# A change to a kernel

A Trainium2 kernel in raw Bass. Each change is traced through the code before it is run; then its result is given, and at the end why.

## The inputs

From the reference program:

~~~python
D_MODEL = 1024
BATCH = 1
SEQ = 256
DEPTH = 2
GRID_W = 64
HEAD_DIM = 64
N_HEADS_TOTAL = D_MODEL // HEAD_DIM
GROUP_HEADS = N_HEADS_TOTAL // 4
GROUP_KV_HEADS = GROUP_HEADS // 2
GQA_GROUP = GROUP_HEADS // GROUP_KV_HEADS
MIX_WIDTH = 4 * GROUP_HEADS * HEAD_DIM
ROPE_THETA = 10000.0
NORM_EPS = 1e-6
Q_BLOCK = 128
NEG_INF = -1e30
NA_WIN_ROWS = 8
NA_WIN_COLS = 16
MLA_Q_RANK = D_MODEL // 4
MLA_KV_RANK = D_MODEL // 8
MLA_NOPE = HEAD_DIM
MLA_ROPE = HEAD_DIM // 2
MLA_V = HEAD_DIM
SW_WINDOW = 128
D_FF = 2816
CONV_W = 3
SPLIT_SIZES = (
    GROUP_HEADS * HEAD_DIM, GROUP_HEADS * HEAD_DIM, GROUP_HEADS * HEAD_DIM,
    MLA_Q_RANK, MLA_KV_RANK, MLA_ROPE,
    GROUP_HEADS * HEAD_DIM, GROUP_KV_HEADS * HEAD_DIM, GROUP_KV_HEADS * HEAD_DIM,
    GROUP_HEADS * HEAD_DIM, GROUP_KV_HEADS * HEAD_DIM, GROUP_KV_HEADS * HEAD_DIM,
)
IN_COLS = sum(SPLIT_SIZES)
HEAD_DIM_2 = D_MODEL // 16
SB_HEADS = 6
ML_HEADS = 6
SG_GROUPS = 4
IN_WIDTH = sum(IN_SIZES)
def setup_inputs(seed=0):
    out = dict(first_inputs(seed))
    for name, value in second_inputs(seed + 1).items():
        if name != "x":
            out[name + "_2"] = value
    return out
def setup_inputs(seed=0):
    import zlib
    import numpy as np
    out = dict(_drawn_inputs(seed))
    spreads = {}
    factors = {'mla_q_gain': 2.866,
     'ax_q_gain': 3.139,
     'ax_k_gain': 3.065,
     'sw_sink': 8.0,
     'conv_b': 4.167,
     'norm1_g_2': 4.338,
     'sb_qn_g_2': 8.0,
     'sb_kn_g_2': 8.0,
     'ml_conv_b_2': 8.0,
     'ml_i_b_2': 64.0,
     'sg_vn_g_2': 8.0,
     'sg_b_2': 8.0,
     'out_g_2': 5.346,
     'norm2_g_2': 8.0}
    for name, (base, spread) in spreads.items():
        noise = np.random.default_rng([zlib.crc32(name.encode()), seed]).standard_normal(out[name].shape)
        drawn = base * np.exp(spread * noise) if base else spread * noise
        out[name] = jnp.asarray(drawn.astype(out[name].dtype))
    for name, factor in factors.items():
        out[name] = (out[name] * factor).astype(out[name].dtype)
    return out
~~~

## The kernel

This version passes the check below. Parts that the changes do not touch are left out, as marked.

~~~python
from collections import namedtuple
from contextlib import ExitStack
import numpy as np
import concourse.bass as bass
from concourse import mybir
F32 = mybir.dt.float32
F32R = mybir.dt.float32r
BF16 = mybir.dt.bfloat16
U32 = mybir.dt.uint32
ALU = mybir.AluOpType
ACT = mybir.ActivationFunctionType
AX = mybir.AxisListType.X
P = 128
T = 256
NT = T // P
D = 1024
# ... lines 17 to 28 left out
NF = FF // P
# ... lines 30 to 52 left out
def build(nc, a, out, dbg=None, blocks=(1, 2)):
    with ExitStack() as ctx:
        sb = lambda name, shape, dt=F32: ctx.enter_context(nc.sbuf_tensor(name, shape, dt))
        X = sb("X", [P, NT, D])
        CON = sb("CON", [P, NCONST])
        ZERO = sb("ZERO", [P, 512], BF16)
# ... lines 59 to 64 left out
        ARENA = sb("ARENA", [P, ARENA_N + 2 * KD * T])
        part_tensors = {}
        bank = [ctx.enter_context(nc.psum_tensor(f"bank{i}", [P, 512], F32)) for i in range(8)]
# ... lines 68 to 71 left out
        def S(name):
            if name not in semaphores:
                semaphores[name] = nc.alloc_semaphore(name)
                numbers_used.add(semaphores[name].num)
            return semaphores[name]
# ... lines 77 to 93 left out
        def shaped(at, *shape):
            n = int(np.prod(shape))
            ap = arena(at, n)
            strides = [int(np.prod(shape[i + 1:])) for i in range(len(shape))]
            return view(ap, *zip(strides, shape))
# ... lines 99 to 111 left out
        def pool_rstd(pool, ss, scale, n):
            nc.gpsimd.tensor_scalar(ss, ss, scale, EPS, ALU.mult, ALU.add)
# ... lines 114 to 117 left out
        def norm_to_ht(tag, l, which, xn_at, junk_at, extra_loads=None, raw=None):
            xn = shaped(xn_at, NT, D)
            junk = shaped(junk_at, NT, D)
            ss = STAT[:, 0:NT]
            def gain(k):
                return GAINS[:, which, l, k:k + 1]
            with nc.Block() as b:
# ... lines 125 to 129 left out
                def _(act):
                    for t in range(NT):
                        nc.scalar.activation(junk[:, t, :], X[:, t, :], ACT.Square,
                                             accum_out=ss[:, t:t + 1]).then_inc(S(tag + "_squares"), 1)
                    for k in range(KD):
                        act.wait_ge(S(tag + "_turned"), k + 1)
                        if raw is not None and k % 2 == 0:
                            nc.scalar.mul(raw[:, k, :], bank[k][:, 0:T], gain(k))
                        nc.scalar.mul(HT_HI[:, k, :], bank[k][:, 0:T], gain(k)).then_inc(S(tag + "_hi"), 1)
# ... lines 139 to 144 left out
                def _(dve):
                    for t in range(NT):
                        dve.wait_ge(S(tag + "_rstd"), t + 1)
                        nc.vector.tensor_scalar(xn[:, t, :], X[:, t, :], ss[:, t:t + 1], None, ALU.mult
                                                ).then_inc(S(tag + "_xn"), 1)
                    for k in range(KD):
                        dve.wait_ge(S(tag + "_hi"), k + 1)
                        if raw is not None and k % 2 == 1:
                            nc.vector.tensor_scalar(raw[:, k, :], bank[k][:, 0:T], gain(k), None, ALU.mult)
                        nc.vector.scalar_tensor_tensor(HT_LO[:, k, :], bank[k][:, 0:T], gain(k), HT_HI[:, k, :],
                                                       ALU.mult, ALU.subtract)
                @b.tensor
                def _(pe):
                    turn_all(pe, tag, xn)
# ... lines 159 to 205 left out
                        linear_load(sp, tag, w_view, raw_at, chunks, q)
                @b.scalar
                def _(act):
                    for n in range(n_units):
                        c, k = n // KD, n % KD
                        if k % 2 == 0:
                            act.wait_ge(S(f"{tag}_w_loaded{n // 2 % PIECES}"), 16 * (n // 2 // PIECES + 1))
                        if n >= UNITS:
                            act.wait_ge(S(tag + "_used"), n - UNITS + 1)
                        nc.scalar.copy(unit(n)[0], raw(n)).then_inc(S(tag + "_hi"), 1)
                        if k == 3 and c >= 1:
                            empty(act, nc.scalar.copy, "act", c - 1)
                    empty(act, nc.scalar.copy, "act", len(chunks) - 1)
                @b.vector
                def _(dve):
                    for n in range(n_units):
                        c, k = n // KD, n % KD
                        dve.wait_ge(S(tag + "_hi"), n + 1)
                        nc.vector.tensor_tensor(unit(n)[1], raw(n), unit(n)[0], ALU.subtract
                                                ).then_inc(S(tag + "_lo"), 1)
                        if k == 3 and c >= 1:
                            empty(dve, nc.vector.tensor_copy, "dve", c - 1)
                    empty(dve, nc.vector.tensor_copy, "dve", len(chunks) - 1)
                    if extra_dve:
                        extra_dve(dve)
                @b.tensor
                def _(pe):
                    for n in range(n_units):
                        c, k = n // KD, n % KD
                        kind, n0, w, d0 = chunks[c]
                        pe.wait_ge(S(tag + "_lo"), n + 1)
                        hi, lo = unit(n)
                        for m, (cc, i) in enumerate(fills):
                            if cc != c:
                                continue
                            if k == 0 and m >= 8:
                                pe.wait_ge(S(f"{tag}_taken_{('act', 'dve')[m % 2]}"), (m - 8) // 2 + 1)
                            tok = slice(i * P, (i + 1) * P)
                            if kind == "rows":
                                last = mm3(bank[m % 8][:, 0:w], HT_HI[:, k, tok], HT_LO[:, k, tok], hi, lo,
                                           k == 0, k == KD - 1)
                            else:
                                last = mm3(bank[m % 8][:, 0:T], hi[:, tok], lo[:, tok], HT_HI[:, k, :],
                                           HT_LO[:, k, :], k == 0, k == KD - 1)
                        last.then_inc(S(tag + "_used"), 1)
        def add_normed(tag, m, gain, gain_sem, junk, last_x_store=None):
            ss = STAT[:, 0:NT]
            with nc.Block() as b:
                @b.scalar
                def _(act):
                    for t in range(NT):
                        nc.scalar.activation(junk[:, t, :], m[:, t, :], ACT.Square,
                                             accum_out=ss[:, t:t + 1]).then_inc(S(tag + "_squares"), 1)
                @b.gpsimd
                def _(pool):
                    pool.wait_ge(S(tag + "_squares"), NT)
                    pool_rstd(pool, ss, 1.0 / D, NT).then_inc(S(tag + "_rstd"), 1)
                @b.vector
                def _(dve):
                    dve.wait_ge(S(tag + "_rstd"), 1)
                    dve.wait_ge(S(gain_sem), 16)
                    for t in range(NT):
                        nc.vector.scalar_tensor_tensor(m[:, t, :], m[:, t, :], ss[:, t:t + 1], gain,
                                                       ALU.mult, ALU.mult)
                    dve.drain()
                    nc.vector.tensor_tensor(X[:, :, :], X[:, :, :], m[:, :, :], ALU.add)
        def rope(dve, x1, x2, y1, y2, cos, sin, t1, t2):
            tt = nc.vector.tensor_tensor
            dve.drain()
            tt(t1, x1, cos, ALU.mult)
            tt(t2, x2, sin, ALU.mult)
            dve.drain()
            tt(y1, t1, t2, ALU.subtract)
            dve.drain()
            tt(t1, x2, cos, ALU.mult)
            tt(t2, x1, sin, ALU.mult)
            dve.drain()
# ... lines 283 to 289 stand in the diff
                for t in range(NT):
# ... lines 291 to 297 stand in the diff
                    pool.wait_ge(S(tag + "_squares"), 2 * t + 2)
                    nc.gpsimd.tensor_scalar(rstd[:, t:t + 1], ss[:, 2 * t:2 * t + 1], ss[:, 2 * t + 1:2 * t + 2], EPS,
                                            ALU.add, ALU.add)
                    pool.drain()
                    nc.gpsimd.tensor_tensor(rstd[:, t:t + 1], rstd[:, t:t + 1], HALF[:, 0:1], ALU.pow
                                            ).then_inc(S(tag + "_rstd"), 1)
            def dve(dve):
                dve.wait_ge(*done)
                dve.wait_ge(S(gain_sem), 16)
                for t in range(NT):
                    for n in (1, 0):
                        if n == 0:
                            dve.wait_ge(S(tag + "_squares"), 2 * t + 1)
                        cols = slice(n * 512, (n + 1) * 512)
                        nc.vector.tensor_tensor(mg[:, t, cols], out_bank[t][n][:, :], gain[:, cols], ALU.mult
                                                ).then_inc(S(tag + "_scaled"), 1)
                dve.drain()
                for t in range(NT):
                    dve.wait_ge(S(tag + "_rstd"), t + 1)
                    nc.vector.scalar_tensor_tensor(X[:, t, :], mg[:, t, :], rstd[:, t:t + 1], X[:, t, :],
                                                   ALU.mult, ALU.add).then_inc(S(tag + "_x"), 1)
            def banks_read(pe):
                pe.wait_ge(S(tag + "_squares"), 2 * NT)
                pe.wait_ge(S(tag + "_scaled"), 2 * NT)
            return stage(act=act, pool=pool, dve=dve, banks_read=banks_read)
        def pre_norm(tag, x_ready, l, which, xn, banks_read=None):
            ss = STAT[:, 120:122]
            def gain(k):
                return GAINS[:, which, l, k:k + 1]
            def act_squares(act):
                for t in range(NT):
                    act.wait_ge(*x_ready(t))
                    nc.scalar.activation(xn[:, t, :], X[:, t, :], ACT.Square, scale=D ** -0.5,
                                         accum_out=ss[:, t:t + 1]).then_inc(S(tag + "_squares"), 1)
            def act_high(act):
                for k in range(KD):
                    act.wait_ge(S(tag + "_turned"), k + 1)
                    nc.scalar.mul(HT_HI[:, k, :], bank[(k + 4) % 8][:, 0:T], gain(k)).then_inc(S(tag + "_hi"), 1)
            def pool(pool):
                for t in range(NT):
                    pool.wait_ge(S(tag + "_squares"), t + 1)
                    nc.gpsimd.tensor_scalar(ss[:, t:t + 1], ss[:, t:t + 1], EPS, None, ALU.add)
                    pool.drain()
                    nc.gpsimd.tensor_tensor(ss[:, t:t + 1], ss[:, t:t + 1], HALF[:, 0:1], ALU.pow
                                            ).then_inc(S(tag + "_rstd"), 1)
            def dve_scale(dve):
                for t in range(NT):
                    dve.wait_ge(S(tag + "_rstd"), t + 1)
                    nc.vector.tensor_scalar(xn[:, t, :], X[:, t, :], ss[:, t:t + 1], None, ALU.mult
                                            ).then_inc(S(tag + "_xn"), 1)
            def dve_low(dve):
                for k in range(KD):
                    dve.wait_ge(S(tag + "_hi"), k + 1)
                    nc.vector.scalar_tensor_tensor(HT_LO[:, k, :], bank[(k + 4) % 8][:, 0:T], gain(k), HT_HI[:, k, :],
                                                   ALU.mult, ALU.subtract).then_inc(S(tag + "_lo"), 1)
            def pe(pe):
                for t in range(NT):
                    pe.wait_ge(S(tag + "_xn"), t + 1)
                    for k in range(KD):
                        if banks_read and t == 0 and k == 4:
                            banks_read(pe)
                        last = nc.tensor.transpose(bank[(k + 4) % 8][:, t * P:(t + 1) * P],
                                                   xn[:, t, k * P:(k + 1) * P], ident)
                        if t == NT - 1:
                            last.then_inc(S(tag + "_turned"), 1)
            return stage(act_squares=act_squares, act_high=act_high, pool=pool, dve_scale=dve_scale, dve_low=dve_low,
                         pe=pe, ready=tag + "_lo")
        def row_linear(tag, w_view, raw_at, unit_at, chunks, first_bank, ring, x_low=None, dst_of=None):
            n_units = KD * len(chunks)
            fills = [(c, t) for c in range(len(chunks)) for t in range(NT)]
            def width(n):
                return chunks[n // KD][1]
            def unit(n):
                u = parts(unit_at + (n % UNITS) * UNIT_N, UNIT_N)
                return u[:, 0:width(n)], u[:, 512:512 + width(n)]
            def raw(n):
                return arena(raw_at + (n // 2 % PIECES) * PIECE_N + (n % 2) * 512, width(n))
            def out_bank(m):
# ... lines 376 to 385 left out
            def empty(eng, copy, who, c):
# ... lines 387 to 390 left out
                copy(dst_of(fills[m][1], *chunks[c]), out_bank(m)[:, 0:chunks[c][1]]
# ... lines 392 to 415 left out
            def pe(pe):
                for n in range(n_units):
# ... lines 418 to 422 left out
                    for m, (cc, t) in enumerate(fills):
# ... lines 424 to 428 left out
                        last = mm3(out_bank(m)[:, 0:width(n)], HT_HI[:, k, tok], HT_LO[:, k, tok], hi, lo,
                                   k == 0, k == KD - 1)
                    last.then_inc(S(tag + "_used"), 1)
            return stage(load=load, act=act, dve=dve, pe=pe, n_units=n_units, pieces=n_units // 2,
                         out_bank=[[out_bank(2 * c + t) for c in range(len(chunks))] for t in range(NT)],
                         done=(S(tag + "_used"), n_units), raw_free=(S(tag + "_lo"), n_units))
        def gated_ffn(tag, l, at, x_low):
# ... lines 436 to 473 left out
            def pe(pe):
# ... lines 475 to 497 left out
                for y in range(4):
                    nc.tensor.matmul(bank[y][:, :], ZERO[:, 0:P], ZERO[:, :], start=True, stop=False,
# ... lines 500 to 523 left out
            def act(act, fill):
                def take_u(s, j, j0):
# ... lines 526 to 528 left out
                    for side in range(2):
                        w1 = conv[:, j0, 4 * side + 1:4 * side + 2]
                        b1 = conv[:, j0, 4 * side + 3:4 * side + 4]
                        last = nc.scalar.activation(cc[s][:, side, :], bank[4 + s][:, side * T:(side + 1) * T],
                                                    ACT.Identity, bias=b1, scale=w1)
# ... lines 534 to 571 left out
                dve_split_up(dve, 0, 1)
                dve_split_up(dve, 1, 2)
                dve_split_down(dve, 0, 1)
            def dve(dve, fill):
                def convolve(s, j, j0):
                    dve.wait_ge(s_("ubank_free"), j + 2)
                    for tap, to, frm in ((0, slice(1, T), slice(0, T - 1)), (2, slice(0, T - 1), slice(1, T))):
                        for side in range(2):
                            u, c = us[s][:, side, :], cc[s][:, side, :]
                            w = conv[:, j0, 4 * side + tap:4 * side + tap + 1]
                            last = nc.vector.scalar_tensor_tensor(c[:, to], u[:, frm], w, c[:, to],
                                                                  ALU.mult, ALU.add)
                        if tap == 0:
                            dve.drain()
                    last.then_inc(s_("conv_ready"), 1)
                def gated(s, j):
                    dve.wait_ge(s_("gelu_ready"), j)
                    nc.vector.tensor_tensor(ge[s], ge[s], cc[s][:, 1, :], ALU.mult)
                    dve.drain()
                    dve.wait_ge(s_("down_used"), j)
                    nc.vector.tensor_copy(g_hi[s], ge[s])
                    dve.drain()
                    nc.vector.tensor_tensor(g_lo[s], ge[s], g_hi[s], ALU.subtract).then_inc(s_("g_ready"), 1)
                    dve.drain()
                    dve.sem_inc(s_("us_free"), 1)
                dve.wait_ge(s_("conv_loaded"), 16)
                with dve.Fori(0, NF // 2 - 1) as it:
                    for s in range(2):
                        convolve(s, it * 2 + (s + 1), it * 2 + s)
                        dve_split_up(dve, s, it * 2 + (s + 3))
                        gated(s, it * 2 + (s + 1))
                        dve_split_down(dve, 1 - s, it * 2 + (s + 2))
                convolve(0, NF - 1, NF - 2)
                gated(0, NF - 1)
                dve_split_down(dve, 1, NF)
                fill(dve, 0, 4)
                convolve(1, NF, NF - 1)
                gated(1, NF)
                fill(dve, 4, 8)
            return stage(sp_early=sp_early, sp_rest=sp_rest, pe_early=pe_early, pe=pe, act_early=act_early, act=act,
                         dve_early=dve_early, dve=dve, out_bank=[[bank[2 * t + n] for n in range(2)] for t in range(NT)],
                         done=(s_("down_used"), NF + 2))
        def first_layers():
            RING_AT, UNIT_AT = 0, PIECES * PIECE_N
            MIX_AT = UNIT_AT + UNITS * UNIT_N
            at = MIX_AT
            def take(n):
                nonlocal at
                at += n
                assert at <= EXTRA_AT, at
                return at - n
            z = shaped(take(NT * IN1), NT, IN1)
            bias_at = take(4 * NT * T)
            bias = shaped(bias_at, 4, NT, T)
            rot_c = shaped(take(NT * 6 * HD), NT, 6 * HD)
            rot_d = shaped(take(NT * 6 * HD), NT, 6 * HD)
            lat = shaped(take(NT * 384), NT, 384)
            latT = shaped(take(3 * T), 3, T)
            qb = shaped(take(NT * 384), NT, 384)
            kvb = shaped(take(NT * 512), NT, 512)
            kb = shaped(take(NT * 384), NT, 384)
            qkT_at = take(18 * T)
            qk_hi = view(parts(qkT_at, 18 * T), (T, 18), (1, T))
            qk_lo = view(parts(UNIT_AT, 18 * T), (T, 18), (1, T))
            mixed_at = take(NT * D)
            gains_at = take(8 + 4 + 384 + 4)
            w_uq = shaped(take(2 * 384), 2, 384)
            w_ukv = arena(take(512), 512)
            c_in_at = take(3 * NT * T)
            s_sb = shaped(c_in_at, 3, NT, T)
            p_sb = shaped(mixed_at, 3, NT, T)
            pT = shaped(take(2 * 2 * T), 2, 2, T)
            post_gain_at = take(2 * D)
            xn = shaped(take(NT * D), NT, D)
            mla_gain = arena(gains_at + 8, 3)
            ax_gain = arena(gains_at + 12, 384)
            sink = arena(gains_at + 396, 4)
# ... lines 649 to 655 stand in the diff
                                                                 for l in range(L)]
            lasting_numbers = [S(name).num for name in lasting]
            def clear_passing():
                nums = sorted(numbers_used.difference(lasting_numbers))
                assert nums == list(range(nums[0], nums[-1] + 1)), nums
                nc.all_engine_barrier(sems_to_clear=range(nums[0], nums[-1] + 1))
            in_linear, out_linear, ring = [], [], [0] * PIECES
            for l in range(L):
                in_linear.append(row_linear("in1", a["w_in"][l].rearrange("(k p) n -> p k n", p=P), RING_AT, UNIT_AT,
                                            in_chunks, 4, ring, x_low="pre_lo",
                                            dst_of=lambda t, n0, w: z[:, t, n0:n0 + w]))
                ring = [ring[q] + len(range(q, in_linear[l].pieces, PIECES)) for q in range(PIECES)]
                out_linear.append(row_linear("out1", a["w_out"][l].rearrange("(k p) n -> p k n", p=P), RING_AT, UNIT_AT,
                                             out_chunks, 0, ring))
                ring = [ring[q] + len(range(q, out_linear[l].pieces, PIECES)) for q in range(PIECES)]
            ffn = [gated_ffn("ffn", l, FFN_AT, "mid_lo") for l in range(L)]
            def load_params(sp, l):
                sp.dma_start(mla_gain, a["mla_gain"][l, :, :]).then_inc(S("prep_params"), 16)
                sp.dma_start(ax_gain, a["ax_gain"][l:l + 1, :].broadcast_to([P, 384])).then_inc(S("prep_params"), 16)
                sp.dma_start(w_uq, a["mla_w_uq"][l].rearrange("(k p) n -> p k n", p=P)).then_inc(S("prep_params"), 16)
                sp.dma_start(w_ukv, a["mla_w_ukv"][l, :, :]).then_inc(S("prep_params"), 16)
                sp.dma_start(sink, a["sw_sink"][l:l + 1, :].broadcast_to([P, 4])).then_inc(S("sink_loaded"), 16)
                sp.dma_start(mix_post, a["mix_post_gain"][l:l + 1, :].broadcast_to([P, D])
                             ).then_inc(S(f"mix_post_{l}"), 16)
                sp.dma_start(ffn_post, a["ffn_post_gain"][l:l + 1, :].broadcast_to([P, D])
                             ).then_inc(S(f"ffn_post_{l}"), 16)
                sp.dma_start(arena(bias_at, 4 * NT * T), a["rpb_rows"][l, :, :]).then_inc(S("rpb_loaded"), 16)
            def nothing(eng, n0, n1):
                pass
            def mix(l):
                ssB = STAT[:, 0:4]
                ssC = view(STAT[:, 16:28], (6, NT), (1, 6))
                sq = shaped(mixed_at, NT, 6 * HD)
                c_in = shaped(c_in_at, NT, 6 * HD)
                t1_at = mixed_at + 768
                t2_at = t1_at + 400
                groups = []
                for g in range(2):
                    groups.append((lambda t, g=g: z[:, t, A_Q + g * P:A_Q + (g + 1) * P], P))
                for g in range(2):
                    groups.append((lambda t, g=g: z[:, t, A_K + g * P:A_K + (g + 1) * P], P))
                for rot in (rot_d, rot_c):
                    for g in range(3):
                        groups.append((lambda t, g=g, rot=rot: rot[:, t, g * P:(g + 1) * P], P))
                for h in range(4):
                    groups.append((lambda t, h=h: qb[:, t, h * 96:(h + 1) * 96], 96))
                for h in range(4):
                    groups.append((lambda t, h=h: kb[:, t, h * 96:(h + 1) * 96], 96))
                READY = [0] * 4 + [1] * 3 + [2] * 3 + [3] * 8
                with nc.Block() as b:
                    @b.sync
                    def _(sp):
                        out_linear[l].load(sp, 0, PIECES)
                    @b.scalar
                    def _(act):
                        junk = shaped(mixed_at + 1600, 256)
                        for t in range(NT):
                            nc.scalar.activation(junk, z[:, t, B_CQ:B_CQ + 256], ACT.Square,
                                                 accum_out=ssB[:, t:t + 1])
                            act.drain()
                            nc.scalar.activation(junk[:, 0:128], z[:, t, B_CKV:B_CKV + 128], ACT.Square,
                                                 accum_out=ssB[:, 2 + t:3 + t])
                            act.drain()
                        act.sem_inc(S("lat_squares"), 1)
                        act.wait_ge(S("prep_params"), 64)
                        for i in range(3):
                            act.wait_ge(S("lat_turned"), i + 1)
                            nc.scalar.mul(latT[:, i, :], bank[i][:, 0:T], mla_gain[:, i:i + 1]
                                          ).then_inc(S("latT_ready"), 1)
                        for t in range(NT):
                            act.wait_ge(S("lat_up"), 2 * t + 1)
                            nc.scalar.copy(qb[:, t, :], bank[4 + t][:, 0:384])
                            act.wait_ge(S("lat_up"), 2 * t + 2)
                            nc.scalar.copy(kvb[:, t, :], bank[6 + t][:, :]).then_inc(S("up_ready"), 1)
                        for g, (_, n) in enumerate(groups):
                            act.wait_ge(S("qk_turned"), g + 1)
                            nc.scalar.copy(qk_hi[0:n, g, :], bank[g % 4][0:n, 0:T]).then_inc(S("qk_hi"), 1)
# ... lines 733 to 856 left out
                with nc.Block() as b:
# ... lines 858 to 905 left out
                            if kind in ("na", "sw"):
                                add = bias[:, i, :, :] if kind == "na" else const("mask_sw", (T, NT), (1, T))
                                nc.vector.scalar_tensor_tensor(s, frm, sc, add, ALU.mult, ALU.add
                                                               ).then_inc(S("att_scaled"), 1)
                            else:
                                nc.vector.tensor_scalar(s, frm, sc, None, ALU.mult).then_inc(S("att_scaled"), 1)
                            dve.drain()
                            last = nc.vector.tensor_reduce(nmax[:, h, :], s, AX, ALU.max, negate=True)
                            if kind == "sw":
                                dve.drain()
                                last = nc.vector.tensor_scalar(nmax[:, h, :], nmax[:, h, :], nsink[:, i:i + 1], None,
                                                               ALU.min)
                            last.then_inc(S("att_max"), 1)
                        def normalised(h):
                            kind, i = heads[h][0], heads[h][6]
                            dve.wait_ge(S("att_exp"), h + 1)
                            if kind == "sw":
                                nc.vector.tensor_tensor(sums[:, h, :], sums[:, h, :], sinke[:, i, :], ALU.add)
                                dve.drain()
                            nc.vector.reciprocal(sums[:, h, :], sums[:, h, :]).then_inc(S("att_recip"), 1)
                            dve.drain()
                            nc.vector.tensor_scalar(p_sb[:, h % 3, 0, :], p_sb[:, h % 3, 0, :], sums[:, h, 0:1], None,
                                                    ALU.mult).then_inc(S("att_probs"), 1)
                        def low_part(pair):
                            dve.wait_ge(S("att_hi"), pair + 1)
                            nc.vector.tensor_tensor(HT_LO[:, pair, :], bank[4 + pair % 2][:, 0:T], HT_HI[:, pair, :],
                                                    ALU.subtract).then_inc(S("att_lo"), 1)
                        dve.wait_ge(S("sink_loaded"), 16)
                        nc.vector.tensor_scalar(nsink, sink, -1.0, None, ALU.mult)
                        for h in range(3):
                            scaled(h)
                        normalised(0)
                        for h in range(NHD):
                            if h + 1 < NHD:
                                normalised(h + 1)
                            if h + 3 < NHD:
                                scaled(h + 3)
                            if h >= 2 and h % 2 == 0:
                                low_part(h // 2 - 1)
                        low_part(NHD // 2 - 1)
                    @b.gpsimd
                    def _(pool):
                        for h in range(NHD):
                            pool.wait_ge(S("att_recip"), h + 1)
                            nc.gpsimd.tensor_scalar(p_sb[:, h % 3, 1, :], p_sb[:, h % 3, 1, :], sums[:, h, 1:2], None,
                                                    ALU.mult).then_inc(S("att_probs_pool"), 1)
                    @b.scalar
                    def _(act):
                        def exps(h):
                            kind, i = heads[h][0], heads[h][6]
                            act.wait_ge(S("att_max"), h + 1)
                            if h >= 3:
                                act.wait_ge(S("att_turned"), h - 2)
                            if kind == "sw":
                                nc.scalar.activation(sinke[:, i, :], nmax[:, h, :], ACT.Exp, bias=sink[:, i:i + 1])
                            for t in range(NT):
                                last = nc.scalar.activation(p_sb[:, h % 3, t, :], s_sb[:, h % 3, t, :], ACT.Exp,
                                                            bias=nmax[:, h, t:t + 1], accum_out=sums[:, h, t:t + 1])
                            last.then_inc(S("att_exp"), 1)
                        def out_turned(h):
                            act.wait_ge(S("att_turned"), h + 1)
                            if h >= 2:
                                act.wait_ge(S("att_values"), h - 1)
                            nc.scalar.copy(pT[:, h % 2, :, :], view(bank[2 + h % 2][:, :], (T, 2), (1, T))
                                           ).then_inc(S("att_probsT"), 1)
                        def high_part(pair):
                            act.wait_ge(S("att_values"), 2 * pair + 2)
                            nc.scalar.copy(HT_HI[:, pair, :], bank[4 + pair % 2][:, 0:T]).then_inc(S("att_hi"), 1)
                        exps(0)
                        exps(1)
                        for h in range(NHD):
                            out_turned(h)
                            if h >= 2 and h % 2 == 0:
                                high_part(h // 2 - 1)
                            if h + 2 < NHD:
                                exps(h + 2)
# ... lines 982 to 991 stand in the diff
                                   after_ffn.banks_read)
                with nc.Block() as b:
                    @b.sync
                    def _(sp):
                        up_down.sp_early(sp)
                        sp.wait_ge(*out.raw_free)
                        if l + 1 < L:
                            following.load(sp, 0, PIECES)
# ... lines 1000 to 1005 stand in the diff
                    @b.gpsimd
                    def _(pool):
                        after_mix.pool(pool)
                        mid.pool(pool)
                        after_ffn.pool(pool)
                        if l + 1 < L:
                            pre.pool(pool)
                    @b.scalar
                    def _(act):
                        out.act(act, 0, out.n_units)
                        up_down.act_early(act)
                        after_mix.act(act)
                        mid.act_squares(act)
                        mid.act_high(act)
                        up_down.act(act, following.act if l + 1 < L else nothing)
                        after_ffn.act(act)
                        if l + 1 < L:
                            pre.act_squares(act)
                            pre.act_high(act)
                            following.act(act, 8, following.n_units)
                    @b.vector
                    def _(dve):
                        out.dve(dve, 0, out.n_units)
                        up_down.dve_early(dve)
                        after_mix.dve(dve)
                        mid.dve_scale(dve)
                        mid.dve_low(dve)
                        up_down.dve(dve, following.dve if l + 1 < L else nothing)
                        after_ffn.dve(dve)
                        if l + 1 < L:
                            pre.dve_scale(dve)
                            pre.dve_low(dve)
                            following.dve(dve, 8, following.n_units)
                    @b.tensor
# ... lines 1040 to 1048 stand in the diff
            pre = pre_norm("pre", lambda t: (S(f"x_loaded{t}"), 16), 0, 0, xn)
            with nc.Block() as b:
                @b.sync
                def _(sp):
                    for t in range(NT):
                        sp.dma_start(X[:, t, :], a["x"][0, t * P:(t + 1) * P, :]).then_inc(S(f"x_loaded{t}"), 16)
                    sp.dma_start(CON[:, :], a["consts"][:, :]).then_inc(S("consts_loaded"), 16)
                    sp.dma_start(GAINS[:, :, :, :], a["norm_gains"]).then_inc(S("gains_loaded"), 16)
                    first.load(sp, 0, PIECES)
                    sp.dma_start(ARENA[:, EXTRA_AT:EXTRA_AT + NCONST1], a["consts1"][:, :]
                                 ).then_inc(S("consts1_loaded"), 16)
                    load_params(sp, 0)
                    first.load(sp, PIECES, first.pieces)
                @b.gpsimd
                def _(pool):
                    nc.gpsimd.memset(HALF[:, :], -0.5)
                    pool.drain()
                    pre.pool(pool)
                @b.scalar
                def _(act):
                    pre.act_squares(act)
                    first.act(act, 0, 6)
                    act.wait_ge(S("gains_loaded"), 16)
                    pre.act_high(act)
                    first.act(act, 6, first.n_units)
                @b.vector
                def _(dve):
                    nc.vector.memset(ZERO[:, :], 0.0)
                    pre.dve_scale(dve)
                    first.dve(dve, 0, 6)
                    dve.wait_ge(S("gains_loaded"), 16)
                    pre.dve_low(dve)
                    first.dve(dve, 6, first.n_units)
                @b.tensor
                def _(pe):
                    pe.wait_ge(S("consts_loaded"), 16)
                    pre.pe(pe)
                    first.pe(pe)
            for l in range(L):
                mix(l)
                clear_passing()
                feed_forward(l)
        def second_layer(l):
            at = 0
            def take(n):
                nonlocal at
                at += n
                assert at <= EXTRA_AT, at
                return at - n
            z = shaped(take(NT * Z2), NT, Z2)
            RING_AT = take(PIECES * PIECE_N)
            UNIT_AT = take(UNITS * UNIT_N)
            qkc_at = take(6 * T)
            qkc = shaped(qkc_at, 6, T)
            qkm = shaped(take(6 * T), 6, T)
            sb_hi = view(parts(take(6 * T), 6 * T), (T, 6), (1, T))
            sb_lo = view(parts(qkc_at, 6 * T), (T, 6), (1, T))
            sq_at = take(NT * D)
            ycat = shaped(take(NT * D), NT, D)
            xn_at = take(4096)
            sgm = shaped(xn_at + NT * D, 6, T)
            work_at = xn_at
            vaug = shaped(take(NT * NH6 * 65), NT, NH6, 65)
            sgw = shaped(take(SGG * P), SGG, P)
            uv = shaped(take(NT * 512), NT, 512)
            og = shaped(take(NT * 384), NT, 384)
            sbg = arena(take(768), 768)
            svg = arena(take(256), 256)
            conv = shaped(take(32), 6, 5)
            ifb = arena(take(2), 2)
            sgb = arena(take(4), 4)
            row_at = take(8 * T)
            def row(i):
                return ARENA[0:NH6, row_at + i * T:row_at + (i + 1) * T]
            w_in = a["w_in_2"][l].rearrange("(k p) n -> p k n", p=P)
            w_out = a["w_out_2"][l].rearrange("(k p) n -> p k n", p=P)
            in_chunks = [("rows", 0, 512, 0), ("rows", 512, 512, 512), ("rows", 1024, 128, 1024),
# ... lines 1126 to 1153 left out
            with nc.Block() as b:
# ... lines 1155 to 1159 left out
                def _(act):
# ... lines 1161 to 1166 left out
                    nc.scalar.activation(row(2), row(2), ACT.Exp, scale=-1.0)
# ... lines 1168 to 1172 left out
                    nc.scalar.activation(row(6), row(6), ACT.Exp, scale=-1.0).then_inc(S("em_ready"), 1)
# ... lines 1174 to 1278 left out
            with nc.Block() as b:
# ... lines 1280 to 1419 left out
                def _(act):
                    def ml_weight(h):
# ... lines 1422 to 1424 left out
                        nc.scalar.activation(ml_wt[h % 2], ml_arg[h % 2], ACT.Exp, scale=-1.0
                                             ).then_inc(S("ml_weight"), 1)
                    for h in range(NH6):
# ... lines 1428 to 1430 left out
                        nc.scalar.activation(lg[h], lg[h], ACT.Exp, scale=-1.0)
# ... lines 1432 to 1436 left out
                    for h in range(NH6):
# ... lines 1438 to 1440 left out
                        nc.scalar.activation(sb_wt[h % 2], lg[h], ACT.Exp, scale=-1.0).then_inc(S("sb_weight"), 1)
# ... lines 1442 to 1445 left out
            with nc.Block() as b:
                def gain(k):
                    return GAINS[:, 4, l, k:k + 1]
                @b.scalar
                def _(act):
                    for t in range(NT):
                        nc.scalar.activation(sq16[:, t, :], ycat[:, t, :], ACT.Square).then_inc(S("y_squares"), 1)
                    for k in range(KD):
                        act.wait_ge(S("y_turned"), k + 1)
                        nc.scalar.mul(HT_HI[:, k, :], bank[k][:, 0:T], gain(k)).then_inc(S("y_hi"), 1)
                @b.vector
                def _(dve):
# ... lines 1458 to 1469 left out
                    for k in range(KD):
                        dve.wait_ge(S("y_hi"), k + 1)
                        nc.vector.scalar_tensor_tensor(HT_LO[:, k, :], bank[k][:, 0:T], gain(k), HT_HI[:, k, :],
# ... lines 1473 to 1491 left out
        def peer(l):
# ... lines 1493 to 1530 left out
            xn = shaped(xn_at, NT, D)
# ... lines 1532 to 1540 left out
            junk = shaped(5 * 2 * D, NT, D)
# ... lines 1542 to 1555 left out
            def run():
                with nc.Block() as b:
# ... lines 1558 to 1580 left out
                    def _(pe):
                        turn_all(pe, "peer", xn)
# ... lines 1583 to 1631 left out
                    def _(act):
# ... lines 1633 to 1651 left out
                        for t in range(NT):
                            nc.scalar.activation(junk[:, t, :], X[:, t, :], ACT.Square,
# ... lines 1654 to 1675 left out
                    def _(dve):
# ... lines 1677 to 1737 left out
                        def quad_dots(q):
                            for i in range(q * QUAD, (q + 1) * QUAD):
# ... lines 1740 to 1742 left out
                                last = v.tensor_tensor_reduce(u, u, xn[:, t, :], 1.0, 0.0, ALU.mult, ALU.add,
# ... lines 1744 to 1761 left out
                        for t in range(NT):
                            dve.wait_ge(S("peer_rstd"), t + 1)
                            v.scalar_tensor_tensor(xn[:, t, :], X[:, t, :], ss[:, t:t + 1], gain_row,
# ... lines 1765 to 1820 left out
    before = tok[:, :, None] < keys
# ... lines 1822 to 1888 left out
~~~

## The check

Each version is built for the chip and then run in the instruction-level simulator with its race detector on. The run must end, and the outputs must be finite and agree with the reference within bounds. A version can fail by a data race, a semaphore race, a deadlock, NaN or inf, wrong values, a read of memory that it has not written, or a refusal by the build. The simulator fills memory that was never written with NaN and refuses most reads of bytes that still belong to an earlier tile.

## Change 1, to the kernel above

~~~diff
--- before.py
+++ after.py
@@ -283,7 +283,10 @@
             return tt(y2, t1, t2, ALU.add)
         def stage(**programs):
             return namedtuple("Stage", programs)(**programs)
-        def post_norm(tag, done, out_bank, gain, gain_sem, mg, junk_bank):
+        def keep_busy(count):
+            for _ in range(count):
+                nc.tensor.matmul(bank[7][:, :], ZERO[:, 0:P], ZERO[:, :], start=True, stop=True)
+        def post_norm(tag, done, out_bank, gain, gain_sem, mg, junk):
             ss, rstd = STAT[:, 112:116], STAT[:, 116:118]
             def act(act):
                 act.wait_ge(*done)
@@ -291,7 +294,7 @@
                     for n in range(2):
                         if n == 1:
                             act.wait_ge(S(tag + "_scaled"), 2 * t + 1)
-                        nc.scalar.activation(junk_bank[t][n][:, :], out_bank[t][n][:, :], ACT.Square, scale=D ** -0.5,
+                        nc.scalar.activation(junk[:, 2 * t + n, :], out_bank[t][n][:, :], ACT.Square, scale=D ** -0.5,
                                              accum_out=ss[:, 2 * t + n:2 * t + n + 1]).then_inc(S(tag + "_squares"), 1)
             def pool(pool):
                 for t in range(NT):
@@ -649,7 +652,7 @@
             mix_post = arena(post_gain_at, D)
             ffn_post = arena(post_gain_at + D, D)
             FFN_AT = MIX_AT
-            junk_bank = [[bank[4 + 2 * t + n] for n in range(2)] for t in range(NT)]
+            junk = shaped(FFN_AT + 18432, 2 * NT, 512)
             in_chunks = [(n, min(512, IN1 - n)) for n in range(0, IN1, 512)]
             out_chunks = [(n, 512) for n in range(0, D, 512)]
             lasting = ["consts1_loaded"] + [f"w_loaded{q}" for q in range(PIECES)] + [f"{gain}_{l}" for gain in ("mix_post", "ffn_post")
@@ -982,10 +985,10 @@
                         high_part(NHD // 2 - 1)
             def feed_forward(l):
                 out, up_down = out_linear[l], ffn[l]
-                after_mix = post_norm("after_mix", out.done, out.out_bank, mix_post, f"mix_post_{l}", xn, junk_bank)
+                after_mix = post_norm("after_mix", out.done, out.out_bank, mix_post, f"mix_post_{l}", xn, junk)
                 mid = pre_norm("mid", lambda t: (S("after_mix_x"), t + 1), l, 1, xn, after_mix.banks_read)
                 after_ffn = post_norm("after_ffn", up_down.done, up_down.out_bank, ffn_post, f"ffn_post_{l}",
-                                      xn, junk_bank)
+                                      xn, junk)
                 if l + 1 < L:
                     following = in_linear[l + 1]
                     pre = pre_norm("pre", lambda t: (S("after_ffn_x"), t + 1), l + 1, 0, xn,
@@ -1000,6 +1003,7 @@
                         up_down.sp_rest(sp)
                         if l + 1 < L:
                             sp.wait_ge(S("after_ffn_scaled"), 2 * NT)
+                            sp.wait_ge(S("after_ffn_squares"), 2 * NT)
                             following.load(sp, PIECES, PIECES + 4)
                             load_params(sp, l + 1)
                             following.load(sp, PIECES + 4, following.pieces)
@@ -1040,9 +1044,11 @@
                     def _(pe):
                         up_down.pe_early(pe)
                         out.pe(pe)
+                        keep_busy(32)
                         mid.pe(pe)
                         up_down.pe(pe)
                         if l + 1 < L:
+                            keep_busy(32)
                             pre.pe(pe)
                             following.pe(pe)
             first = in_linear[0]
~~~

### Trace

Step 1. The hunks in order.
- Hunk 1 adds `keep_busy(count)`: matmuls of `ZERO[:, 0:P]` with `ZERO` into all of `bank[7]`, start and stop true. It renames the last `post_norm` parameter to `junk`.
- Hunk 2: the Square output moves from a PSUM bank to `junk[:, 2 * t + n, :]`.
- Hunk 3: `junk = shaped(FFN_AT + 18432, 2 * NT, 512)`, so [128, 4, 512] fp32, 2048 words per partition.
- Hunk 4 passes `junk` to both post_norms.
- Hunk 5: SP also waits `after_ffn_squares` >= 4.
- Hunk 6: 32 filler matmuls after `out.pe`, and 32 after `up_down.pe` when l + 1 < L.

Step 2. Operands. The filler has K = 128, M = 128, N = 512, which is one 2 KiB bank. The existing `nc.tensor.matmul(bank[y][:, :], ZERO[:, 0:P], ZERO[:, :], ...)` has the same shape. `ZERO` is BF16 [P, 512], written by `nc.vector.memset(ZERO[:, :], 0.0)` in the first Block. `clear_passing()` with its all-engine barrier lies between that and any `feed_forward`. The Square reads PSUM and writes fp32 SBUF, legal for ScalarE. Both are legal.

Step 3. First filler group: does anything hold live data in bank 7? `out_linear` has first_bank 0 and 2 chunks × 2 token tiles, so fills 0..3 and banks 0..3. ACT and DVE empty or square those four banks only. The attention work on PSUM lies in an earlier Block, behind `clear_passing()`. The body of `pe_early` is left out, but `mid.pe` overwrites banks 4..7 and 0..3 before `up_down.pe`, so no result kept in bank 7 could survive there anyway. The old ACT junk writes to banks 4..7 are gone with hunk 2; had they stayed, the t=1, n=1 write would have met the filler in bank 7.

Step 4. Filler against the transposes after it. `mid.pe` at k=3 writes `bank[7]` after waiting `mid_xn` >= 1. Both writers are TensorE, and the Trainium skill's TensorE page states that matmuls start and complete in program order. Both use full 128-row operands, so there are no different row tiles. ACT reads bank 7 after `mid_turned` >= 4, attached to the t=1 transpose, later than all 32 fillers. The filler's start flag clears written-bits of bank 7 only; transposes overwrite, and the sums in banks 0..3 are untouched.

Step 5. Second filler group, issued with no wait after `up_down.pe`. The last known readers of bank 7 are `mid.act_high` and `mid.dve_low` at k=3. `dve_low` waits `mid_hi` >= 4 and then increments `mid_lo`. `gated_ffn` gets "mid_lo" as `x_low`; its wait is in left-out lines, but the up matmuls need every HT_LO slice. The FFN's visible PSUM use is `bank[4 + s]`, s in 0..1, and `bank[y]`, y in 0..3. `following.act` and `following.dve` in `fill` cover units 0..7, all chunk 0, and the emptying pattern acts only from c >= 1. `after_ffn` reads banks 0..3. No visible reader of bank 7 is concurrent.

Step 6. Where does junk lie? Relative to MIX_AT = FFN_AT, with IN1 = 768 + 416 + 512 + 512 = 2208: z ends at 4416, bias 6464, rot_c 7232, rot_d 8000, lat 8768, latT 9536, qb 10304, kvb 11328, kb 12096, qkT 16704, mixed 18752, gains 19152, w_uq 19920, w_ukv 20432, c_in 21968, pT 22992, post gains 25040, xn 27088. Junk is 18432..20480. It covers the tail of mixed, the small gains, w_uq, w_ukv and 48 words of c_in. It misses `mix_post`, `ffn_post` and xn, which both post_norms use. The extent is in bounds, since xn ends later and passes the `EXTRA_AT` assert.

Step 7. Layer-0 parameters under junk: `mla_gain`, `ax_gain`, `sink`, `w_uq` and `w_ukv` are read in `mix(l)`, before the barrier. In `feed_forward(l)` the squares write after it. `load_params(sp, l + 1)` then rewrites those bytes by DMA. The old wait, scaled >= 4, implies only squares >= 3: DVE for t=1, n=0 waits `2 * t + 1` = 3. The fourth square, junk 19968..20480, could still be writing over w_ukv. The added wait for 2 * NT = 4 orders exactly that square before the DMA.

Step 8. Can the new wait hang or be met wrongly? ACT's fourth square waits scaled >= 3, which DVE gives at t=1, n=1 with no wait on SP. ACT reaches it after `fill`, whose loads SP issued before these waits. The semaphore gets 4 increments per layer, and `clear_passing` runs in each layer between `mix(l)` and `feed_forward(l)`. The wait is reachable.

Step 9. Does junk overlap live FFN buffers? The layout is in left-out lines. A sizing from the visible use: raw up pieces 2 × 2048, their halves 2 × 4096, raw down 2 × 1024, halves 2 × 2048 sum to 4096 + 8192 + 2048 + 4096 = 18432, if the halves take one word per element as `parts(qkT_at, 18 * T)` suggests. Then us (2 × 512) and cc (2 × 512) would fill the next 2048 words exactly. This is an inference, and conv or a prefetched weight there would break it.

Step 10. If junk lies on us and cc, are the uses ordered? In `after_mix`, squares precede rstd, `after_mix_x`, mid, `mid_lo`, the up matmuls and then `take_u` and the `cc` write, all on the chain. In `after_ffn`, `act.wait_ge(*done)` needs `down_used` = NF + 2, which follows `g_ready` of the last tile, and that follows its convolution and gating on DVE. The last readers of us and cc are done before the first square.

Step 11. Other writers near junk in the block: `following.act` and `following.dve` write z at 0..4416 and the units below MIX_AT, and ring loads go below MIX_AT. Squares' values are unused; only `accum_out` in `ss` matters, unchanged. The banks_read waits remain in `mid` and `pre` before k=4.

Step 12. Weighing. No fault follows from the printed lines. The riskiest access is the `after_mix` square into FFN_AT + 18432, since early FFN loads and splits run beside it; the size count in step 9 speaks for it but the layout is unseen. The riskiest reuse that can be checked, `load_params` over junk, is closed by `sp.wait_ge(S("after_ffn_squares"), 2 * NT)`. The expected result is a pass, with a data race as the leading alternative.

Verdict before the run: it passes the check (chance of passing: 84 in 100).

### Result

The version passed the check. It also gave the right result on a Trainium2 chip.

## Why change 1 passed

A near version failed with a data race:

~~~text
RaceCondition: Single-core race (core 0)
WRITE(ARENA) without proper synchronization with prior op WRITE(ARENA) which is Activation instruction #406, but this WRITE is only synchronized with Activation instructions through #405. The current op is SDMA packets on HWDGE queue of SP (qSPDynamicHW) engines 0,1,2,3,4,5,6,7,8,9,10,11,12,13,14,15 (#101 on engine 0).
Prior Instruction I-2074 : ACT Activation wait:S[after_ffn_scaled]>=3 out=[dt.float32@ARENA_set+36352:[[49920, 128], [1, 512]], dt.float32@STAT_set+115:[[192, 128], [1, 1]]] in=[dt.float32@bank3_set:[[512, 128], [1, 512]], 0, 0.03125, 0] func=ActivationFunctionType.Square  update:S[after_ffn_squares]++1
[cut]
~~~

From that version to this one:

~~~diff
--- before.py
+++ after.py
@@ -1004,4 +1004,5 @@
                         if l + 1 < L:
                             sp.wait_ge(S("after_ffn_scaled"), 2 * NT)
+                            sp.wait_ge(S("after_ffn_squares"), 2 * NT)
                             following.load(sp, PIECES, PIECES + 4)
                             load_params(sp, l + 1)
~~~

The easiest place to break was the reuse of `junk` in the `after_ffn` block. `junk = shaped(FFN_AT + 18432, 2 * NT, 512)` covers words 18432 to 20480 from `MIX_AT`, and its fourth slice is 19968 to 20480. By the printed `take` calls, `w_ukv` is 19920 to 20432, and `load_params(sp, l + 1)` refills it by DMA in this block.

`after_ffn_scaled` at 4 proves only three squares: the DVE's last scaling waits for `2 * t + 1` = 3. The fourth square itself waits only for scaled 3, so it may still be writing then. `sp.wait_ge(S("after_ffn_squares"), 2 * NT)` orders it before the DMA. The increment sits on the activation, and the Trainium skill's PSUM page says engine-attached updates fire on completion.

The near version differs by that line alone. Its message names the Square with `wait:S[after_ffn_scaled]>=3` as #406, writing 512 words of `ARENA`, and an SP DMA synchronized only through #405. The DMA is likely the `w_ukv` load, the only one in `load_params` that overlaps the fourth slice. The rule comes from the message: two writes of the same bytes need an order. The reported chip result covers this version; no chip run of the near version is shown.

The trace in hindsight. Step 7 decided it: scaled 4 gives squares 3, and the fourth square meets `w_ukv`, very likely the pair behind the near version's message, which names the square but, as printed, not the load. The sums of step 6 recount correctly. Step 8 leaves out the DVE's own `dve.wait_ge(S(gain_sem), 16)`; that gain's load was issued earlier, so the conclusion stands. Steps 3 and 5 rested in part on the left-out `pe_early`, `up_down.pe` and emptying lines. Steps 9 and 10 guessed the FFN layout and the last reads of `us` and `cc`. The pass shows that the simulator found no race there, but does not confirm the guessed layout.

To carry over. When scratch output moves from PSUM to SBUF words that a later DMA refills, check that the DMA's wait covers the last scratch write itself; a neighbouring engine's counter may prove only all but the last.
